# A change to a kernel

A Trainium2 kernel in raw Bass. Each change is traced through the code before it is run; then its result is given, and at the end why.

## The inputs

From the reference program:

~~~python
D_MODEL = 1024
BATCH = 1
SEQ = 256
DEPTH = 2
N_A_LAYERS = DEPTH // 2
N_B_LAYERS = DEPTH - N_A_LAYERS
MLSTM_HEADS = 4
MLSTM_INNER = 2 * D_MODEL
MLSTM_HEAD_DIM = MLSTM_INNER // MLSTM_HEADS
CONV_WIDTH = 4
MLSTM_CHUNK = 128
ATTN_HEADS = 16
ATTN_HEAD_DIM = D_MODEL // ATTN_HEADS
MOBA_BLOCK = 256
MOBA_TOPK = 3
MOBA_QCHUNK = 32
N_EXPERTS = 16
N_GROUPS = 4
EXPERTS_PER_GROUP = N_EXPERTS // N_GROUPS
MOE_TOPK = 2
D_FF_EXPERT = 512
MOE_ROW_BLOCK = 256
DEEPNORM_ALPHA = (2.0 * DEPTH) ** 0.25
DEEPNORM_BETA = (8.0 * DEPTH) ** -0.25
LN_EPS = 1e-5
N_MOD_PER_LAYER = 6
D_FF = 2816
FFN_RESID = 0.5
EPS = 1e-6
GM_WIDTH = 512
GM_GROUPS = 4
GM_GROUP_DIM = GM_WIDTH // GM_GROUPS
GM_CHUNK = 128
MLA_HEADS = 8
MLA_Q_RANK = 384
MLA_KV_RANK = 256
MLA_NOPE = 64
MLA_ROPE = 32
MLA_QK_DIM = MLA_NOPE + MLA_ROPE
MLA_V = 64
MLA_WIDTH = MLA_HEADS * MLA_V
ROPE_THETA = 10000.0
Q_BLOCK = 128
SSD_HEADS = 8
SSD_HEAD_DIM = 64
SSD_INNER = SSD_HEADS * SSD_HEAD_DIM
SSD_GROUPS = 2
def setup_inputs(seed=0):
    out = dict(first_inputs(seed))
    for name, value in second_inputs(seed + 1).items():
        if name != "x":
            out[name + "_2"] = value
    return out
def setup_inputs(seed=0):
    import zlib
    import numpy as np
    out = dict(_drawn_inputs(seed))
    spreads = {}
    factors = {'a_gn_g': 8.0,
     'a_skip': 8.0,
     'gm_v_norm_2': 7.39,
     'mla_q_norm_2': 8.0,
     'mla_kv_norm_2': 5.56,
     'mla_q_gain_2': 8.0,
     'mla_k_gain_2': 8.0,
     'ssd_conv_b_2': 3.019}
    for name, (base, spread) in spreads.items():
        noise = np.random.default_rng([zlib.crc32(name.encode()), seed]).standard_normal(out[name].shape)
        drawn = base * np.exp(spread * noise) if base else spread * noise
        out[name] = __import__('jax').numpy.asarray(drawn.astype(out[name].dtype))
    for name, factor in factors.items():
        out[name] = (out[name] * factor).astype(out[name].dtype)
    return out
~~~

## The kernel

This version passes the check below. Parts that the changes do not touch are left out, as marked.

~~~python
from contextlib import ExitStack
import numpy as np
import concourse.bass as bass
from concourse import mybir
F32 = mybir.dt.float32
F32R = mybir.dt.float32r
I32 = mybir.dt.int32
ALU = mybir.AluOpType
ACT = mybir.ActivationFunctionType
AX = mybir.AxisListType
P = 128
T = 256
TT = T // P
D = 1024
DC = D // P
DEPTH = 2
# ... lines 17 to 33 left out
FF = 2816
# ... lines 35 to 55 left out
WSLOTS = 4
# ... lines 57 to 64 left out
HB = 128
SLOTS = 64
PAIRS = NE // 2
# ... lines 68 to 71 left out
BODY = 4
STEPS = FF // HB
WBUFS = 3
# ... lines 75 to 85 left out
class Signal:
    def __init__(self, sem):
        self.sem, self.seen = sem, {}
    def upto(self, who, n=1):
        self.seen[who] = self.seen.get(who, 0) + n
        return self.seen[who]
def build(nc, A, out):
    ctx = ExitStack()
    with ctx:
        def sb(name, shape, dt=F32):
            return ctx.enter_context(nc.sbuf_tensor(name, shape, dt))
# ... lines 97 to 102 stand in the diff
            pass
        x_hi = sb("x_hi", [P, DC, T])
        with nc.sbuf_tensor("ada_parts", [P, DC * T], F32) as ada_parts:
            pass
        x_lo = sb("x_lo", [P, DC, T])
        with nc.sbuf_tensor("SQ", [P, DC, T], F32) as SQ:
# ... lines 109 to 111 left out
        ident = sb("ident", [P, P])
# ... lines 113 to 138 left out
        eps_rms = sb("eps_rms", [P, 1])
        one_c = sb("one_c", [P, 1])
        nrm = sb("nrm", [P, 2, T])
        sm = sb("sm", [P, 540])
        with nc.sbuf_tensor("arena", [P, 18904], F32) as arena:
            pass
        with ExitStack() as overlay:
            def part(name, shape):
                return overlay.enter_context(nc.sbuf_tensor(name, shape, F32))
# ... lines 148 to 151 left out
        with ExitStack() as overlay:
            wt_mix = [part(name, [P, 2, DC * P]) for name in ("wx_hi", "wx_lo")]
        with ExitStack() as overlay:
            part("before_w_in", [P, 12336])
# ... lines 156 to 163 stand in the diff
        sg = sb("sg", [P, 2, T])
        bank = [ctx.enter_context(nc.psum_tensor(f"bank{i}", [P, 512], F32)) for i in range(4)]
        yacc = [ctx.enter_context(nc.psum_tensor(f"yacc{i}", [P, 512], F32)) for i in range(4)]
        def ysum(m):
            return yacc[m // 2][:, (m % 2) * T:(m % 2 + 1) * T]
        def view(off, *shape, parts=P):
            n = int(np.prod(shape))
            v = arena[0:parts, off:off + n]
            if len(shape) == 2:
                return v.rearrange("p (a b) -> p a b", a=shape[0])
            if len(shape) == 3:
                return v.rearrange("p (a b c) -> p a b c", a=shape[0], b=shape[1])
            return v
        col = {}
        for t, rows in enumerate(TABLE):
# ... lines 179 to 182 left out
        def vec(name, i):
            t, r = col[name]
            return pcol[:, t, r + i:r + i + 1]
# ... lines 186 to 192 left out
        bank_full = [sem(f"bank_full{i}") for i in range(4)]
        bank_drained = [sem(f"bank_drained{i}") for i in range(4)]
# ... lines 195 to 198 left out
        out_landed = sem("out_landed")
# ... lines 200 to 206 left out
        x_ready = Signal(sem("x_ready"))
        sum_ready = Signal(sem("sum_ready"))
        centered = Signal(sem("centered"))
        squared = Signal(sem("squared"))
# ... lines 211 to 223 left out
        hsq_ready = Signal(sem("hsq_ready"))
        router_exp = Signal(sem("router_exp"))
# ... lines 226 to 234 stand in the diff
        y0_summed = sem("y0_summed")
        y1_summed = sem("y1_summed")
        sum_done = sem("sum_done")
        part_scattered = sem("part_scattered")
        normed = Signal(sem("normed"))
        wt_hi_ready, wt_lo_ready = sem("wt_hi_ready"), sem("wt_lo_ready")
        x_hi_ready, x_lo_ready = Signal(sem("x_hi_ready")), Signal(sem("x_lo_ready"))
# ... lines 242 to 250 left out
        down_done = Signal(sem("down_done"))
# ... lines 252 to 275 left out
        uses = {}
        freed = []
        tags = []
        def bank_of(name):
            return bank[uses[name] % 4]
        def full(name):
            k = uses[name]
            return bank_full[k % 4], k // 4 + 1
        def drained(name):
            k = uses[name]
            return bank_drained[k % 4], k // 4 + 1
# ... lines 287 to 295 left out
        def pair_drained(l, i, odd, step):
            b, n = pair_use(l, i, odd, step)
            return bank_drained[b], n + 1
        def pair_bank(l, i, odd, step):
            return bank[pair_use(l, i, odd, step)[0]]
        def pair_drain_sem(l, i, odd, step):
            return bank_drained[pair_use(l, i, odd, step)[0]]
# ... lines 303 to 309 left out
                pair(PAIRS // 2 - 1, odd)
# ... lines 311 to 321 stand in the diff
            tiles = [(f"m{l}.{tag}{m}", f"m{l}.{unit}", DC, cols, m % 4)
                     for tag, unit, cols, ms in (("cq", "cq", QR, range(3)), ("ckv", "ckv", KVR + ROPE, range(2)),
                                                 ("xbc", "xbc0", 512, range(4)), ("xbc", "xbc1", 512 + SH, range(4, 8)),
                                                 ("u", "u", GMW, range(4)), ("z", "z", SI, range(4))) for m in ms]
            split[f"mix{l}"] = first, tiles
            first += len(tiles)
            tiles = []
# ... lines 329 to 335 stand in the diff
        xin = view(512, TT, D)
# ... lines 337 to 393 left out
        Ph = [view(O2 + 3072 + 512 * i, TT, T) for i in range(2)]
# ... lines 395 to 401 stand in the diff
            mm = nc.tensor.matmul
            def fill(name):
                k = len(uses)
                uses[name] = k
                if k >= 4:
                    pe.wait_ge(bank_drained[k % 4], k // 4)
                return bank[k % 4]
            def filled(name, ins):
                ins.then_inc(bank_full[uses[name] % 4], 1)
# ... lines 411 to 427 left out
            def part_product(phase, q, hi, lo, fresh=False):
                first, tiles = split[phase]
                name, _, n, _, _ = tiles[q]
                b = fill(name)
                for i, (w, x) in enumerate(((0, hi), (1, hi), (0, lo))):
                    if i < 2:
                        pe.wait_ge((wt_hi_ready, wt_lo_ready)[i], first + q + 1)
                    w = part_tile(w, phase, q)
                    for k in range(n):
                        if fresh and i != 1:
                            ready = x_lo_ready if i else x_hi_ready
                            pe.wait_ge(ready.sem, ready.upto("pe"))
# ... lines 440 to 445 stand in the diff
                b = fill(name)
                for k in range(n):
                    if fresh is not None:
                        pe.wait_ge(fresh.sem, fresh.upto("pe"))
                    if moved is not None:
                        pe.wait_ge(*drained(f"{moved}{k}"))
                    last = mm(b[:, 0:T], ones[:, :], src[:, k, :], start=(k == 0), stop=(k == n - 1))
                filled(name, last)
# ... lines 454 to 601 left out
                head_out(h)
# ... lines 603 to 642 stand in the diff
                    down(0, j, first=(j == 0))
                with pe.Fori(1, turns) as i:
                    for j in range(BODY):
                        up(i, j + 1)
                        down(i, j)
                for j in range(rest):
# ... lines 649 to 656 stand in the diff
            def routing(l):
                b = fill(f"logits{l}")
# ... lines 659 to 883 left out
            layer_norm("ln10")
# ... lines 885 to 894 stand in the diff
                def token_major(name, i, w, src, n):
                    b = fill(name)
                    for k in range(w.shape[1]):
# ... lines 898 to 1015 left out
                for n in range(NB):
                    for hf in range(2):
                        weights(f"{t}g{n}.{hf}", wait=False)
# ... lines 1019 to 1025 left out
                    for m in range(DC):
                        part_product(f"merge{l}", q, y_hi, y_lo)
                        q += 1
                for hf in range(2):
# ... lines 1030 to 1046 stand in the diff
        def _(act):
            f = nc.scalar.activation
            def evac(name, dst, src=None, func=ACT.Copy, last=True, **kw):
                act.wait_ge(*full(name))
                ins = f(dst, bank_of(name)[0:dst.shape[0], 0:T] if src is None else src, func, **kw)
                if last:
                    ins.then_inc(drain_sem(name), 1)
            for t, rows in enumerate(TABLE):
# ... lines 1055 to 1059 left out
                if t == 0:
# ... lines 1061 to 1063 left out
                    f(cT[:, :, :], pcol[:, t_c, r_c:r_c + DC].unsqueeze(2).broadcast_to([P, DC, 32]), ACT.Silu).then_inc(c_ready, 1)
# ... lines 1065 to 1069 left out
            def conv_silu(m, dst, bias, n):
                act.wait_ge(conv_summed.sem, conv_summed.upto("act"))
                f(dst[:, m, :], dst[:, m, :], ACT.Silu, bias=vec(bias, n)).then_inc(conv_ready.sem, 1)
            def high(phase, q):
                first, tiles = split[phase]
                if q >= len(tiles):
                    return
                u = tags.index(tiles[q][1])
# ... lines 1078 to 1084 stand in the diff
                f(x_hi[:, k, :].bitcast(F32R), H[:, k, :], ACT.Copy).then_inc(x_hi_ready.sem, 1)
            for q in range(WBUFS):
                high("w_in", q)
# ... lines 1088 to 1136 left out
            def squares(fresh, moved=None):
                for k in range(DC):
                    if moved is None:
                        act.wait_ge(fresh.sem, fresh.upto("act"))
                    else:
                        act.wait_ge(*drained(f"{moved}{k}"))
                    f(SQ[:, k, :], X[:, k, :], ACT.Square).then_inc(squared.sem, 1)
            def layer_norm(tag, outs):
                squares(centered)
                evac(f"{tag}.var", nrm[:, 0, :], func=ACT.Sqrt, scale=1.0 / D, bias=eps_ln[:, :])
                for n, (dst, ready) in enumerate(outs):
                    for k in range(DC):
# ... lines 1149 to 1157 stand in the diff
                for n in range(2 * TT):
                    i, half = divmod(n, 2)
                    evac(f"ht{l}.{n}", Htok[:, i, :, half * (P // 2):(half + 1) * (P // 2)],
                         bank_of(f"ht{l}.{n}")[:, :].rearrange("p (c k) -> p k c", k=DC))
            def moe(l):
# ... lines 1163 to 1177 left out
                with act.If(flag > 0):
                    act.wait_ge(over_filled[l], 1)
                    f(gT, bank[0][0:NE, 0:T], ACT.Copy).then_inc(over_moved[l], 1)
# ... lines 1181 to 1183 left out
                            .then_inc(over_moved[l], 1)
                    with act.Fori(0, NE) as e:
# ... lines 1186 to 1192 stand in the diff
                    act.wait_ge(w_landed[u % WSLOTS], i * 48 + 48 * (u // WSLOTS + 1))
# ... lines 1194 to 1217 stand in the diff
                    step(0, j)
                with act.Fori(1, turns) as i:
# ... lines 1220 to 1260 left out
            attention("moba", AH, oa, projected)
            layer_norm("ln10", [(H, h_ready)])
# ... lines 1263 to 1276 stand in the diff
                    high(f"mix{l}", m + 2)
# ... lines 1278 to 1358 left out
                for n in range(NB):
                    for m in range(DC):
# ... lines 1361 to 1363 left out
                        if m == 0:
# ... lines 1365 to 1371 left out
                            if n:
                                act.wait_ge(*full(f"{t}br{n - 1}.{DC - 1}"))
                            f(y_hi[:, :, :].bitcast(F32R), (yA, yB, yC)[n], ACT.Copy).then_inc(y_hi_ready.sem, 1)
                    for m in range(DC):
                        high(f"merge{l}", q + WBUFS)
                        q += 1
                        if n == NB - 1:
                            act.wait_ge(merged_ready.sem, merged_ready.upto("act"))
                            f(x_hi[:, m, :].bitcast(F32R), merged[:, m, :], ACT.Copy).then_inc(x_hi_ready.sem, 1)
# ... lines 1381 to 1391 stand in the diff
            tt, ts, stt = v.tensor_tensor, v.tensor_scalar, v.scalar_tensor_tensor
            steps = [0]
            def link(ins):
                ins.then_inc(dve_steps, 1)
                steps[0] += 1
                dve.wait_ge(dve_steps, steps[0])
            def moved(name, ins):
                ins.then_inc(drain_sem(name), 1)
            def rows(ap, n):
                return ap.unsqueeze(1).broadcast_to([ap.shape[0], n, ap.shape[1]])
# ... lines 1402 to 1412 left out
            def finish_ada(n0, n1):
# ... lines 1414 to 1418 left out
                for g in range(0, 4 * ADA_UNITS, 3 * DC):
                    first, end = max(g + DC, c0), min(g + 3 * DC, c1)
# ... lines 1421 to 1441 left out
            def low(phase, q):
                first, tiles = split[phase]
                if q < len(tiles):
                    dve.wait_ge(wt_hi_ready, first + q + 1)
                    tt(part_tile(1, phase, q).bitcast(F32R), raw_tile(phase, q), part_tile(0, phase, q),
                       ALU.subtract).then_inc(wt_lo_ready, 1)
# ... lines 1448 to 1558 left out
            def layer_norm(tag, layer, s, outs=()):
# ... lines 1560 to 1602 left out
                for m in range(DC):
                    last = ts(X[:, m, :], X[:, m, :], lnv[:, 5, m:m + 1], None, ALU.add)
# ... lines 1605 to 1617 stand in the diff
                gate, e, selp = s3(0, TT, NE), s3(32, TT, NE), s3(200, TT, NE)
                top, tot = sm[:, 192:194], sm[:, 194:196]
                dve.wait_ge(*full(f"logits{l}"))
# ... lines 1621 to 1667 left out
            def moe(l):
# ... lines 1669 to 1678 left out
                def pair(i, odd):
                    last_pair = isinstance(i, int) and 2 * i + odd == PAIRS - 1
                    if not last_pair:
                        first = isinstance(i, int) and 2 * i + odd == 0
# ... lines 1683 to 1691 left out
                    v.tensor_copy(S_e, pair_bank(l, i, odd, "S")[:, 0:T]).then_inc(pair_drain_sem(l, i, odd, "S"), 1)
# ... lines 1693 to 1695 left out
                    v.tensor_copy(ye[:, 0:512], pair_bank(l, i, odd, "d0")[:, :]) \
                        .then_inc(pair_drain_sem(l, i, odd, "d0"), 1)
# ... lines 1698 to 1700 left out
                with dve.If(flag > 0):
                    blocks = FE // HB
                    dve.wait_ge(over_moved[l], NE // 2 + 1)
                    with dve.Fori(0, NE) as e:
                        for n in range(blocks):
                            dve.wait_ge(over_silu[l], e * blocks + n + 1)
                            tt(sgw_o, sg_o, gbc[:, bass.ds(e, 1), :].rearrange("p a t -> p (a t)"), ALU.mult) \
                                .then_inc(over_scaled[l], 1)
# ... lines 1709 to 1715 stand in the diff
                    tt(w_lo[:, j % 2, part, :].bitcast(F32R),
# ... lines 1717 to 1730 stand in the diff
                        for part in range(2):
# ... lines 1732 to 1744 stand in the diff
                    step(0, j)
# ... lines 1746 to 1750 left out
            def attention(tag, heads, score):
# ... lines 1752 to 1754 left out
                def scores(h):
                    name, c, S = f"{tag}.s{h}", 64 + 8 * (h % 2), Ss[h % 2]
                    dve.wait_ge(*full(name))
# ... lines 1758 to 1804 left out
            layer_norm("ln10", 1, 0, [(H, *modulation(1, 1), h_ready)])
# ... lines 1806 to 1826 stand in the diff
                dve.wait_ge(pad_cleared.sem, pad_cleared.upto("dve"))
                x8, a8, u8 = sm[:, 128:144], sm[:, 144:160], sm[:, 160:176]
                dtv, da = sm[:, 416:432].rearrange("p (i h) -> p i h", i=TT), sm[:, 432:448].rearrange("p (i h) -> p i h", i=TT)
                for name, src, n, gain, r in (("cq", cq, 3, "qn", 0), ("ckv", ckv, 2, "kvn", 1)):
                    dve.wait_ge(*drained(f"{t}{name}ms"))
# ... lines 1832 to 1935 left out
                for n in range(NB):
# ... lines 1937 to 1943 left out
                    for m in range(DC):
                        name, gate = f"{t}br{n}.{m}", sig[n % 2][:, m, :]
                        dve.wait_ge(*full(name))
# ... lines 1947 to 1956 left out
                        low(f"merge{l}", q + WBUFS)
# ... lines 1958 to 1970 stand in the diff
            def slot_free(u):
                if u >= WSLOTS:
                    sp.wait_ge(*freed[u - WSLOTS])
            def load(tag, *pieces):
# ... lines 1975 to 1979 left out
                for n, (src, k) in enumerate(pieces):
                    cols = src.shape[1]
# ... lines 1982 to 1987 left out
            def swiglu(tag, sources):
                u0, d0 = nxt[0], freed[nxt[0]][1] - 1
                assert tags[u0] == f"{tag}.0"
                def step(i, j):
                    u = (u0 + j) % WSLOTS
                    wg, wu, wd = sources(i, j)
                    o = DC * HB
                    for n, src in enumerate((wg, wu)):
                        sp.dma_start(wring[:, u, n * o:(n + 1) * o].rearrange("p (k n) -> p k n", k=DC), src) \
                            .then_inc(w_landed[u], 16)
                    sp.dma_start(wring[:, u, 2 * o:2 * o + D], wd).then_inc(w_landed[u], 16)
                turns, rest = swiglu_turns(STEPS)
                for j in range(BODY):
                    slot_free(u0 + j)
                    step(0, j)
                with sp.Fori(1, turns) as i:
                    for j in range(BODY):
                        sp.wait_ge(w_lo_ready[2], i * BODY + (d0 + j + 1 - BODY))
                        step(i, j)
                for j in range(rest):
                    sp.wait_ge(w_lo_ready[2], turns * BODY + d0 + j + 1 - BODY)
                    step(turns, j)
                nxt[0] += STEPS
# ... lines 2011 to 2087 left out
            for n in range(2):
                cols = slice(n * 512, (n + 1) * 512)
# ... lines 2090 to 2093 left out
            for l in range(DEPTH):
# ... lines 2095 to 2107 left out
                    load(f"{t}br{n}", (A["w_branch_2"][l, n], 4))
                for hf in range(2):
# ... lines 2110 to 2120 stand in the diff
            n_steps = [0]
            def link(ins):
                ins.then_inc(pool_steps, 1)
                n_steps[0] += 1
                pool.wait_ge(pool_steps, n_steps[0])
# ... lines 2126 to 2148 left out
            g.affine_select(out=alibi[:, :, :], in_=alibi[:, :, :], compare_op=ALU.is_ge, fill=NEG, **r_less_c)
            g.iota(slot_no[:, :], pattern=[[1, SLOTS]], base=1, channel_multiplier=0,
                   allow_small_or_imprecise_dtypes=True).then_inc(consts_made, 1)
            for l in range(DEPTH):
                first, tiles = split[f"mix{l}"]
                for q in range(len(tiles)):
                    pool.wait_ge(wt_hi_ready, first + q + 1)
                    g.tensor_tensor(part_tile(1, f"mix{l}", q).bitcast(F32R), raw_tile(f"mix{l}", q),
                                    part_tile(0, f"mix{l}", q), ALU.subtract).then_inc(wt_lo_ready, 1)
_INS = ['x', 'c', 'w_ada', 'b_ada', 'ln_g', 'ln_b', 'a_w_in', 'a_conv_w', 'a_conv_b', 'a_wq', 'a_wk', 'a_wv', 'a_w_if',
# ... lines 2159 to 2178 left out
~~~

## The check

Each version is built for the chip and then run in the instruction-level simulator with its race detector on. The run must end, and the outputs must be finite and agree with the reference within bounds. A version can fail by a data race, a semaphore race, a deadlock, NaN or inf, wrong values, a read of memory that it has not written, or a refusal by the build. The simulator fills memory that was never written with NaN and refuses most reads of bytes that still belong to an earlier tile.

## Change 1, to the kernel above

~~~diff
--- before.py
+++ after.py
@@ -97,6 +97,8 @@
         def sem(name):
             return ctx.enter_context(nc.semaphore(name))
         wring = sb("wring", [P, WSLOTS, WCOLS])
+        with nc.sbuf_tensor("Xt", [P, TT, D], F32) as Xt:
+            pass
         X = sb("X", [P, DC, T])
         H = sb("H", [P, DC, T])
         with nc.sbuf_tensor("H2", [P, DC, T], F32) as H2:
@@ -156,8 +158,7 @@
             wt_w_in = [part(name, [P, WBUFS, DC * P]) for name in ("wi_hi", "wi_lo")]
         w_hi = sb("w_hi", [P, 2, 3, DC * HB])
         w_lo = sb("w_lo", [P, 2, 3, DC * HB])
-        h_hi = sb("h_hi", [P, DC, T])
-        h_lo = sb("h_lo", [P, DC, T])
+        h_split = sb("h_split", [P, DC, 2, T])
         hid_hi = sb("hid_hi", [P, 2, T])
         hid_lo = sb("hid_lo", [P, 2, T])
         hid = sb("hid", [P, T])
@@ -226,9 +227,17 @@
         route_ready = Signal(sem("route_ready"))
         silu_ready = Signal(sem("silu_ready"))
         h_mix_ready = Signal(sem("h_mix_ready"))
-        h_ffn_ready = Signal(sem("h_ffn_ready"))
         h_hi_ready = Signal(sem("h_hi_ready"))
-        h_lo_ready = Signal(sem("h_lo_ready"))
+        xt_ready = sem("xt_ready")
+        squares_summed = Signal(sem("squares_summed"))
+        std_ready = Signal(sem("std_ready"))
+        rstd_ready = Signal(sem("rstd_ready"))
+        rows_scaled = Signal(sem("rows_scaled"))
+        rbc_ready = Signal(sem("rbc_ready"))
+        right_ready = sem("right_ready")
+        gate_ready = sem("gate_ready")
+        hid_split = sem("hid_split")
+        o_summed = sem("o_summed")
         w_hi_ready, w_lo_ready = ([sem(f"{name}_{part}_ready") for name in ("gate", "up", "down")]
                                   for part in ("hi", "lo"))
         hid_ready = sem("hid_ready")
@@ -311,11 +320,20 @@
         split = {}
         def raw_tile(phase, q):
             _, tag, k, cols, m = split[phase][1][q]
+            if k == 2:
+                o = m * 2 * cols
+                return wring[:, tags.index(tag) % WSLOTS, o:o + 2 * cols].rearrange("p (k n) -> p k n", k=2)
             return wring[:, tags.index(tag) % WSLOTS, 0:k * cols].rearrange("p (k n) -> p k n", k=k)[:, :, m * P:(m + 1) * P]
         def part_tile(lo, phase, q):
-            k = split[phase][1][q][2]
+            k, cols = split[phase][1][q][2:4]
+            n = cols if k == 2 else P
             w = (wt_w_in if phase == "w_in" else wt_mix if "mix" in phase else wt_merge)[lo]
-            return w[:, q % w.shape[1], 0:k * P].rearrange("p (k n) -> p k n", k=k)
+            return w[:, q % w.shape[1], 0:k * n].rearrange("p (k n) -> p k n", k=k)
+        def tile_done(phase, q):
+            name, _, k, _, m = split[phase][1][q]
+            if k == 2:
+                return o_summed, DC * int(phase[-1]) + q - (len(split[phase][1]) - DC) + 1
+            return full(name)
         split["w_in"] = 0, [(f"w_in{m}", f"a_w_in{m // 4}", DC, 512, m % 4) for m in range(2 * DIC)]
         first = 2 * DIC
         for l in range(DEPTH):
@@ -329,7 +347,7 @@
             for n in range(NB):
                 tiles += [(f"m{l}.g{n}.{m}", f"m{l}.g{n}.{m // 4}", DC, 512, m % 4) for m in range(DC)]
                 tiles += [(f"m{l}.br{n}.{m}", f"m{l}.br{n}", 4, D, m) for m in range(DC)]
-            tiles += [(f"m{l}.o{m}", f"m{l}.o{m // 4}", DC, 512, m % 4) for m in range(DC)]
+            tiles += [(f"m{l}.o{m}", f"m{l}.o{m // 4}", 2, 512, m % 4) for m in range(DC)]
             split[f"merge{l}"] = first, tiles
             first += len(tiles)
         prow = view(0, 4, P)
@@ -395,7 +413,16 @@
         CB = [view(O2 + 4096 + 512 * i, TT, T) for i in range(SG)]
         sig = [view(14400 + 2048 * i, DC, T) for i in range(2)]
         merged = view(3072, DC, T)
-        xo = view(0, TT, D)
+        right = H2[:, 0:2, :]
+        scaled = H2[:, 2:4, :]
+        squared_x = [SQ[:, 4 * i:4 * i + 4, :].rearrange("p a t -> p (a t)") for i in range(TT)]
+        x_ss, x_std, x_rstd = sm[:, 532:534], sm[:, 534:536], sm[:, 536:538]
+        row_scale = nrm[:, 0, :]
+        def x_piece(phase, n):
+            if phase == 0:
+                return full_drained[f"xt{n}"]
+            return xt_ready, 4 * (phase - 1) + n + 1
+        full_drained = {}
         block = ctx.enter_context(nc.Block())
         @block.tensor
         def _(pe):
@@ -440,6 +467,22 @@
                         last = mm(b[:, 0:T], w[:, k, :].bitcast(F32R), x[:, k, :].bitcast(F32R),
                                   start=(i + k == 0), stop=(i == 2 and k == n - 1))
                 filled(name, last)
+            def out_product(l, q, hf, m):
+                phase = f"merge{l}"
+                pe.wait_ge(wt_hi_ready, split[phase][0] + q + 1)
+                pe.wait_ge(wt_lo_ready, split[phase][0] + q + 1)
+                w_hi, w_lo = (part_tile(lo, phase, q) for lo in range(2))
+                for a in range(2):
+                    k = 2 * m + a
+                    if hf == 0:
+                        pe.wait_ge(x_hi_ready.sem, x_hi_ready.upto("pe"))
+                        pe.wait_ge(x_lo_ready.sem, x_lo_ready.upto("pe"))
+                    for i in range(TT):
+                        for n, (x, w) in enumerate(((x_hi, w_hi), (x_hi, w_lo), (x_lo, w_hi))):
+                            last = mm(yacc[2 * hf + i][:, :], x[:, k, i * P:(i + 1) * P].bitcast(F32R),
+                                      w[:, a, :].bitcast(F32R), start=(k == n == 0), stop=(k == DC - 1 and n == 2),
+                                      skip_group_check=True)
+                last.then_inc(o_summed, 1)
             def split_by(phase, q):
                 freed[-1] = wt_lo_ready, split[phase][0] + q + 1
             def column_sums(name, src, n, fresh=None, moved=None):
@@ -603,40 +646,80 @@
             def layer_norm(tag):
                 column_sums(f"{tag}.mean", X, DC, sum_ready)
                 column_sums(f"{tag}.var", SQ, DC, squared)
-            def rms_norm(tag):
-                column_sums(f"{tag}.ms", SQ, DC, squared)
+            def turn_tokens():
+                pe.wait_ge(x_ready.sem, x_ready.upto("pe", DC))
+                for n in range(4):
+                    hf, i = divmod(n, 2)
+                    b = fill(f"xt{n}")
+                    for m in range(4):
+                        last = nc.tensor.transpose(b[:, m * P:(m + 1) * P], X[:, 4 * hf + m, i * P:(i + 1) * P], ident[:, :])
+                    filled(f"xt{n}", last)
+                    full_drained[f"xt{n}"] = drained(f"xt{n}")
+            def turn_features(tag, phase):
+                for kk in range(DC // 2):
+                    if kk % 2 == 0:
+                        for i in range(TT):
+                            pe.wait_ge(*x_piece(phase, kk + i))
+                    b = fill(f"{tag}.x{kk}")
+                    for a in range(2):
+                        for i in range(TT):
+                            o = a * T + i * P
+                            k = 2 * kk + a
+                            last = nc.tensor.transpose(b[:, o:o + P], Xt[:, i, k * P:(k + 1) * P], ident[:, :])
+                    filled(f"{tag}.x{kk}", last)
+            def scale_rows():
+                pe.wait_ge(rstd_ready.sem, rstd_ready.upto("pe"))
+                for i in range(TT):
+                    last = mm(yacc[0][:, i * P:(i + 1) * P], x_rstd[:, i:i + 1].broadcast_to([P, P]), ident[:, :],
+                              start=True, stop=True)
+                last.then_inc(rows_scaled.sem, 1)
             def swiglu(tag):
                 u0, k0, d0 = len(tags), len(uses), down_done.upto("base", 0)
                 def r(ap):
                     return ap.bitcast(F32R)
                 def up(i, j, fresh=False):
-                    k = k0 + j
-                    pe.wait_ge(bank_drained[k % 4], i * (BODY // 4) + k // 4)
-                    b = bank[k % 4]
                     for g in range(2):
-                        for n, (w, x) in enumerate(((w_hi, h_hi), (w_lo, h_hi), (w_hi, h_lo))):
-                            if n < 2:
-                                pe.wait_ge((w_hi_ready, w_lo_ready)[n][g], i * BODY + (d0 + j + 1))
+                        k = k0 + 2 * j + g
+                        pe.wait_ge(bank_drained[k % 4], i * (2 * BODY // 4) + k // 4)
+                        b = bank[k % 4]
+                        pe.wait_ge(w_hi_ready[g], i * BODY + (d0 + j + 1))
+                        pe.wait_ge(w_lo_ready[g], i * BODY + (d0 + j + 1))
+                        def whole(c, start, stop):
+                            return mm(b[:, :], r(w_hi[:, j % 2, g, c * HB:(c + 1) * HB]),
+                                      r(h_split[:, c, :, :].rearrange("p a t -> p (a t)")), start=start, stop=stop,
+                                      skip_group_check=True)
+                        def left(c, start, stop):
+                            return mm(b[:, 0:T], r(w_lo[:, j % 2, g, c * HB:(c + 1) * HB]), r(h_split[:, c, 0, :]),
+                                      start=start, stop=stop, skip_group_check=True)
+                        if fresh:
                             for c in range(DC):
-                                if fresh and g == 0 and n != 1:
-                                    part = h_lo_ready if n else h_hi_ready
-                                    pe.wait_ge(part.sem, part.upto("pe"))
-                                last = mm(b[:, g * T:(g + 1) * T], r(w[:, j % 2, g, c * HB:(c + 1) * HB]), r(x[:, c, :]),
-                                          start=(n + c == 0), stop=(n == 2 and c == DC - 1))
-                    last.then_inc(bank_full[k % 4], 1)
+                                if g == 0:
+                                    pe.wait_ge(h_hi_ready.sem, h_hi_ready.upto("pe"))
+                                left(c, c == 0, False)
+                            for c in range(DC):
+                                if g == 0 and c % 2 == 0:
+                                    pe.wait_ge(*drained(f"{tag}.x{c // 2}"))
+                                last = whole(c, False, c == DC - 1)
+                        else:
+                            for c in range(DC):
+                                whole(c, c == 0, False)
+                                last = left(c, False, c == DC - 1)
+                        last.then_inc(bank_full[k % 4], 1)
                 def down(i, j, first=False, final=False):
                     for ready in (w_hi_ready, w_lo_ready):
                         pe.wait_ge(ready[2], i * BODY + (d0 + j + 1))
                     pe.wait_ge(hid_ready, i * BODY + (d0 + j + 1))
-                    for m in range(DC):
-                        if final and m and m % 2 == 0:
+                    for y in range(4):
+                        hf, t = divmod(y, 2)
+                        if final and y:
                             last.then_inc(sum_done, 1)
                         for n, (w, x) in enumerate(((w_hi, hid_hi), (w_lo, hid_hi), (w_hi, hid_lo))):
-                            last = mm(ysum(m), r(w[:, j % 2, 2, m * P:(m + 1) * P]), r(x[:, j % 2, :]),
-                                      start=first and m % 2 == 0 and n == 0, stop=final and m % 2 == 1 and n == 2,
-                                      skip_group_check=True)
+                            last = mm(yacc[y][:, :], r(x[:, j % 2, t * P:(t + 1) * P]),
+                                      r(w[:, j % 2, 2, hf * 512:(hf + 1) * 512]), start=first and n == 0,
+                                      stop=final and n == 2, skip_group_check=True)
                     last.then_inc(down_done.sem, 1)
                 up(0, 0, True)
+                scale_rows()
                 turns, rest = divmod(STEPS - 1, BODY)
                 for j in range(BODY):
                     up(0, j + 1)
@@ -649,8 +732,9 @@
                     up(turns, j + 1)
                     down(turns, j)
                 down(turns, rest, final=True)
+                for s in range(2 * STEPS):
+                    uses[f"{tag}.{s}"] = k0 + s
                 for s in range(STEPS):
-                    uses[f"{tag}.{s}"] = k0 + s
                     tags.append(f"{tag}.{s}")
                     freed.append((w_lo_ready[2], d0 + s + 1))
                 down_done.upto("base", STEPS)
@@ -885,10 +969,12 @@
             routing(1)
             moe(1)
             layer_norm("ln11")
+            turn_tokens()
             for l in range(DEPTH):
-                rms_norm(f"f1{l}")
+                turn_features(f"f1{l}", 3 * l)
                 swiglu(f"f1{l}")
-                rms_norm(f"mx{l}")
+                turn_features(f"mx{l}", 3 * l + 1)
+                scale_rows()
                 t = f"m{l}."
                 def unit(tag, k, n):
                     return weights(t + tag)[:, 0:k * n].rearrange("p (k n) -> p k n", k=k)
@@ -1030,17 +1116,10 @@
                     weights(f"{t}o{hf}", wait=False)
                     split_by(f"merge{l}", q + 3)
                     for m in range(4):
-                        part_product(f"merge{l}", q, x_hi, x_lo, hf + m == 0)
+                        out_product(l, q, hf, m)
                         q += 1
-                rms_norm(f"f2{l}")
+                turn_features(f"f2{l}", 3 * l + 2)
                 swiglu(f"f2{l}")
-            pe.wait_ge(x_ready.sem, DC * (1 + 2 * DEPTH))
-            for i in range(TT):
-                for hf in range(2):
-                    b = fill(f"out{i}.{hf}")
-                    for m in range(4):
-                        last = nc.tensor.transpose(b[:, m * P:(m + 1) * P], X[:, 4 * hf + m, i * P:(i + 1) * P], ident[:, :])
-                    filled(f"out{i}.{hf}", last)
         def swiglu_turns(steps):
             return divmod(steps, BODY)
         @block.scalar
@@ -1078,7 +1157,7 @@
                 act.wait_ge(w_landed[u % WSLOTS], 48 * (u // WSLOTS + 1))
                 bufs = 2 if "mix" in phase else WBUFS
                 if q >= bufs:
-                    act.wait_ge(*full(tiles[q - bufs][0]))
+                    act.wait_ge(*tile_done(phase, q - bufs))
                 f(part_tile(0, phase, q).bitcast(F32R), raw_tile(phase, q), ACT.Copy).then_inc(wt_hi_ready, 1)
             for k in range(DC):
                 act.wait_ge(h_ready.sem, h_ready.upto("act"))
@@ -1149,9 +1228,17 @@
                         act.wait_ge(normed.sem, normed.upto("act"))
                         offset = lnv[:, 2 * n + 1, k:k + 1] if dst is not X else vec("ln_b", (2 * DEPTH - 1) * DC + k)
                         f(dst[:, k, :], dst[:, k, :], ACT.Identity, bias=offset).then_inc(ready.sem, 1)
-            def rms_norm(tag, moved=None):
-                squares(x_ready, moved)
-                evac(f"{tag}.ms", nrm[:, 0, :], func=ACT.Sqrt, scale=1.0 / D, bias=eps_rms[:, :])
+            def token_scale(phase):
+                for i in range(TT):
+                    for hf in range(2):
+                        act.wait_ge(*x_piece(phase, 2 * hf + i))
+                    last = f(squared_x[i], Xt[:, i, :], ACT.Square, accum_out=x_ss[:, i:i + 1])
+                last.then_inc(squares_summed.sem, 1)
+                act.wait_ge(squares_summed.sem, squares_summed.upto("act"))
+                f(x_std, x_ss, ACT.Sqrt, scale=1.0 / D, bias=eps_rms[:, :]).then_inc(std_ready.sem, 1)
+            def scale_rows():
+                act.wait_ge(rows_scaled.sem, rows_scaled.upto("act"))
+                f(row_scale, yacc[0][:, 0:T], ACT.Copy).then_inc(rbc_ready.sem, 1)
             def routing(l):
                 act.wait_ge(*drained(f"logits{l}"))
                 f(sm[:, 32:64], sm[:, 32:64], ACT.Exp).then_inc(router_exp.sem, 1)
@@ -1186,7 +1273,7 @@
                         for n in range(FE // HB):
                             act.wait_ge(over_up[l], e * (FE // HB) + n + 1)
                             f(sg_o, bank[1][:, 0:T], ACT.Silu).then_inc(over_silu[l], 1)
-            def swiglu(tag, n):
+            def swiglu(tag, n, gain, l, phase):
                 k0, d0, u0 = uses[f"{tag}.0"], n * STEPS, tags.index(f"{tag}.0")
                 def high(i, j, part):
                     u = u0 + j
@@ -1194,24 +1281,33 @@
                     f(w_hi[:, j % 2, part, :].bitcast(F32R), wring[:, u % WSLOTS, part * DC * HB:(part + 1) * DC * HB],
                       ACT.Copy).then_inc(w_hi_ready[part], 1)
                 def step(i, j, ahead=2):
-                    k = k0 + j
-                    act.wait_ge(bank_full[k % 4], i + k // 4 + 1)
-                    f(sg[:, j % 2, :], bank[k % 4][:, 0:T], ACT.Silu).then_inc(silu_ready.sem, 1)
-                    if ahead == 2:
-                        for part in range(2):
-                            high(i, j + 2, part)
+                    first = isinstance(i, int) and i == j == 0
+                    for g in range(2):
+                        k = k0 + 2 * j + g
+                        act.wait_ge(bank_full[k % 4], i * (2 * BODY // 4) + k // 4 + 1)
+                        if not first:
+                            act.wait_ge(bank_drained[(k - 2) % 4], i * (2 * BODY // 4) + (k - 2) // 4 + 1)
+                        f(right[:, g, :], bank[k % 4][:, T:2 * T], ACT.Copy).then_inc(right_ready, 1)
+                        if first and g == 0:
+                            scale_rows()
+                        if ahead == 2:
+                            high(i, j + 2, g)
+                    act.wait_ge(gate_ready, i * BODY + (d0 + j + 1))
+                    f(sg[:, j % 2, :], scaled[:, 0, :], ACT.Silu).then_inc(silu_ready.sem, 1)
                     if ahead >= 1:
-                        if not (isinstance(i, int) and i == j == 0):
+                        if not first:
                             act.wait_ge(down_done.sem, i * BODY + (d0 + j))
                         high(i, j + 1, 2)
-                high(0, 0, 0)
-                for k in range(DC):
-                    act.wait_ge(h_ffn_ready.sem, h_ffn_ready.upto("act"))
-                    f(h_hi[:, k, :].bitcast(F32R), H[:, k, :], ACT.Copy).then_inc(h_hi_ready.sem, 1)
-                    if k == 3:
-                        high(0, 0, 1)
-                high(0, 1, 0)
-                high(0, 1, 1)
+                for j in range(2):
+                    for part in range(2):
+                        high(0, j, part)
+                for kk in range(DC // 2):
+                    act.wait_ge(*full(f"{tag}.x{kk}"))
+                    for a in range(2):
+                        k = 2 * kk + a
+                        f(h_split[:, k, 0, :].bitcast(F32R), bank_of(f"{tag}.x{kk}")[:, a * T:(a + 1) * T], ACT.Copy,
+                          scale=vec(gain, l * DC + k)).then_inc(h_hi_ready.sem, 1)
+                token_scale(phase)
                 high(0, 0, 2)
                 turns, rest = swiglu_turns(STEPS)
                 for j in range(BODY):
@@ -1263,14 +1359,21 @@
             routing(1)
             moe(1)
             layer_norm("ln11", [(X, x_ready)])
+            act.wait_ge(*full("xt3"))
+            for n in range(4):
+                hf, i = divmod(n, 2)
+                evac(f"xt{n}", Xt[:, i, hf * 512:(hf + 1) * 512], bank_of(f"xt{n}")[:, :])
             for l in range(DEPTH):
-                rms_norm(f"f1{l}")
-                swiglu(f"f1{l}", 2 * l)
-                rms_norm(f"mx{l}")
+                swiglu(f"f1{l}", 2 * l, "ffn1", l, 3 * l)
                 t = f"m{l}."
                 high(f"mix{l}", 0)
+                token_scale(3 * l + 1)
+                scale_rows()
                 for k in range(DC):
-                    act.wait_ge(h_mix_ready.sem, h_mix_ready.upto("act"))
+                    if k % 2 == 0:
+                        act.wait_ge(h_mix_ready.sem, h_mix_ready.upto("act"))
+                    else:
+                        act.wait_ge(*drained(f"mx{l}.x{k // 2}"))
                     f(x_hi[:, k, :].bitcast(F32R), H[:, k, :], ACT.Copy).then_inc(x_hi_ready.sem, 1)
                 high(f"mix{l}", 1)
                 for m in range(3):
@@ -1381,11 +1484,7 @@
                 for m in range(DC):
                     high(f"merge{l}", q + WBUFS)
                     q += 1
-                rms_norm(f"f2{l}", f"{t}o")
-                swiglu(f"f2{l}", 2 * l + 1)
-            for i in range(TT):
-                for hf in range(2):
-                    evac(f"out{i}.{hf}", xo[:, i, hf * 512:(hf + 1) * 512], bank_of(f"out{i}.{hf}")[:, :])
+                swiglu(f"f2{l}", 2 * l + 1, "ffn2", l, 3 * l + 2)
         @block.vector
         def _(dve):
             v = nc.vector
@@ -1605,13 +1704,9 @@
                 link(last)
             def modulation(layer, s):
                 return (layer * 2 + s) * 3 * DC, ((layer * 2 + s) * 3 + 1) * DC
-            def rms_norm(tag, gain, l, ready):
-                dve.wait_ge(*drained(f"{tag}.ms"))
-                link(v.reciprocal(nrm[:, 0, :], nrm[:, 0, :]))
-                for k in range(DC):
-                    stt(H[:, k, :], X[:, k, :], vec(gain, l * DC + k), nrm[:, 0, :], ALU.mult, ALU.mult) \
-                        .then_inc(ready.sem, 1)
-                dve.wait_ge(ready.sem, ready.upto("dve", DC))
+            def token_rstd():
+                dve.wait_ge(std_ready.sem, std_ready.upto("dve"))
+                v.reciprocal(x_rstd, x_std).then_inc(rstd_ready.sem, 1)
             def routing(l):
                 def s3(a, n, m):
                     return sm[:, a:a + n * m].rearrange("p (n m) -> p n m", n=n)
@@ -1709,7 +1804,7 @@
                             dve.wait_ge(over_scaled[l], e * blocks + n + 1)
                             tt(hid_o, sgw_o, bank[1][:, T:2 * T], ALU.mult).then_inc(over_hid[l], 1)
                     dve.wait_ge(over_down[l], NE * blocks)
-            def swiglu(tag, n):
+            def swiglu(tag, n, gain, l, ahead):
                 k0, d0, u0 = uses[f"{tag}.0"], n * STEPS, tags.index(f"{tag}.0")
                 def low(i, j, part):
                     dve.wait_ge(w_hi_ready[part], i * BODY + (d0 + j + 1))
@@ -1717,14 +1812,24 @@
                        wring[:, (u0 + j) % WSLOTS, part * DC * HB:(part + 1) * DC * HB], w_hi[:, j % 2, part, :],
                        ALU.subtract).then_inc(w_lo_ready[part], 1)
                 def step(i, j, ahead=2):
-                    k = k0 + j
+                    first = isinstance(i, int) and i == j == 0
+                    for g in range(2):
+                        k = k0 + 2 * j + g
+                        dve.wait_ge(right_ready, i * (2 * BODY) + (2 * (d0 + j) + g + 1))
+                        tt(scaled[:, g, :], bank[k % 4][:, 0:T], right[:, g, :], ALU.add).then_inc(bank_drained[k % 4], 1)
+                    for g in range(2):
+                        k = k0 + 2 * j + g
+                        dve.wait_ge(bank_drained[k % 4], i * (2 * BODY // 4) + k // 4 + 1)
+                    if first:
+                        dve.wait_ge(rbc_ready.sem, rbc_ready.upto("dve"))
+                    tt(scaled, scaled, rows(row_scale, 2), ALU.mult).then_inc(gate_ready, 1)
+                    dve.wait_ge(gate_ready, i * BODY + (d0 + j + 1))
                     dve.wait_ge(silu_ready.sem, i * BODY + (d0 + j + 1))
-                    if not (isinstance(i, int) and i == j == 0):
+                    if not first:
                         dve.wait_ge(hid_ready, i * BODY + (d0 + j))
-                    up = bank[k % 4][:, T:2 * T]
-                    tt(hid[:, :], sg[:, j % 2, :], up, ALU.mult)
-                    tt(hid_hi[:, j % 2, :].bitcast(F32R), sg[:, j % 2, :], up, ALU.mult).then_inc(bank_drained[k % 4], 1)
-                    dve.wait_ge(bank_drained[k % 4], i + k // 4 + 1)
+                    tt(hid[:, :], sg[:, j % 2, :], scaled[:, 1, :], ALU.mult)
+                    tt(hid_hi[:, j % 2, :].bitcast(F32R), sg[:, j % 2, :], scaled[:, 1, :], ALU.mult).then_inc(hid_split, 1)
+                    dve.wait_ge(hid_split, i * BODY + (d0 + j + 1))
                     tt(hid_lo[:, j % 2, :].bitcast(F32R), hid[:, :], hid_hi[:, j % 2, :], ALU.subtract) \
                         .then_inc(hid_ready, 1)
                     if ahead == 2:
@@ -1732,13 +1837,19 @@
                             low(i, j + 2, part)
                     if ahead >= 1:
                         low(i, j + 1, 2)
-                low(0, 0, 0)
-                for k in range(DC):
-                    dve.wait_ge(h_hi_ready.sem, h_hi_ready.upto("dve"))
-                    tt(h_lo[:, k, :].bitcast(F32R), H[:, k, :], h_hi[:, k, :], ALU.subtract).then_inc(h_lo_ready.sem, 1)
-                low(0, 0, 1)
-                low(0, 1, 0)
-                low(0, 1, 1)
+                if ahead:
+                    for j in range(2):
+                        for part in range(2):
+                            low(0, j, part)
+                    return
+                for kk in range(DC // 2):
+                    for a in range(2):
+                        k = 2 * kk + a
+                        dve.wait_ge(h_hi_ready.sem, h_hi_ready.upto("dve"))
+                        last = stt(h_split[:, k, 1, :].bitcast(F32R), bank_of(f"{tag}.x{kk}")[:, a * T:(a + 1) * T],
+                                   vec(gain, l * DC + k), h_split[:, k, 0, :], ALU.mult, ALU.subtract)
+                    moved(f"{tag}.x{kk}", last)
+                token_rstd()
                 low(0, 0, 2)
                 turns, rest = swiglu_turns(STEPS)
                 for j in range(BODY):
@@ -1806,21 +1917,41 @@
             routing(1)
             moe(1)
             layer_norm("ln11", 1, 1)
-            done = [0]
-            def half_step(tag):
-                swiglu(tag, done[0] // STEPS)
-                done[0] += STEPS
-                for m in range(DC):
-                    if m < DC - 2:
-                        dve.wait_ge(sum_done, (done[0] // STEPS - 1) * (DC // 2 - 1) + m // 2 + 1)
+            halves = [(f"f{i + 1}{l}", 2 * l + i, f"ffn{i + 1}", l) for l in range(DEPTH) for i in range(2)]
+            def ffn_weights(n):
+                swiglu(*halves[n], True)
+            def half_step(n):
+                swiglu(*halves[n], False)
+                if n % 2 and n + 1 < len(halves):
+                    ffn_weights(n + 1)
+                for y in range(4):
+                    hf, i = divmod(y, 2)
+                    if y < 3:
+                        dve.wait_ge(sum_done, 3 * n + y + 1)
                     else:
-                        dve.wait_ge(down_done.sem, done[0])
-                    stt(X[:, m, :], ysum(m), 0.5, X[:, m, :], ALU.mult, ALU.add).then_inc(x_ready.sem, 1)
+                        dve.wait_ge(down_done.sem, (n + 1) * STEPS)
+                    x = Xt[:, i, hf * 512:(hf + 1) * 512]
+                    stt(x, yacc[y][:, :], 0.5, x, ALU.mult, ALU.add).then_inc(xt_ready, 1)
+            ffn_weights(0)
             for l in range(DEPTH):
-                rms_norm(f"f1{l}", "ffn1", l, h_ffn_ready)
-                half_step(f"f1{l}")
-                rms_norm(f"mx{l}", "mix", l, h_mix_ready)
+                half_step(2 * l)
+                token_rstd()
+                dve.wait_ge(rbc_ready.sem, rbc_ready.upto("dve"))
                 for k in range(DC):
+                    kk, a = divmod(k, 2)
+                    name = f"mx{l}.x{kk}"
+                    dve.wait_ge(*full(name))
+                    last = stt(H[:, k, :], bank_of(name)[:, a * T:(a + 1) * T], vec("mix", l * DC + k), row_scale,
+                               ALU.mult, ALU.mult)
+                    if a:
+                        moved(name, last)
+                    else:
+                        last.then_inc(h_mix_ready.sem, 1)
+                for k in range(DC):
+                    if k % 2 == 0:
+                        dve.wait_ge(h_mix_ready.sem, h_mix_ready.upto("dve"))
+                    else:
+                        dve.wait_ge(*drained(f"mx{l}.x{k // 2}"))
                     x_low(H, k)
                 t = f"m{l}."
                 v.memset(xb[:, :, 0:PAD], 0.0).then_inc(pad_cleared.sem, 1)
@@ -1958,13 +2089,18 @@
                         q += 1
                         if n == NB - 1:
                             x_low(merged, m)
-                for m in range(DC):
-                    dve.wait_ge(*full(f"{t}o{m}"))
-                    moved(f"{t}o{m}", tt(X[:, m, :], bank_of(f"{t}o{m}")[:, 0:T], X[:, m, :], ALU.add))
+                def add_out(hf):
+                    for i in range(TT):
+                        dve.wait_ge(o_summed, DC * l + 4 * (hf + 1))
+                        x = Xt[:, i, hf * 512:(hf + 1) * 512]
+                        tt(x, yacc[2 * hf + i][:, :], x, ALU.add).then_inc(xt_ready, 1)
+                for m in range(DC - WBUFS):
                     low(f"merge{l}", q + WBUFS)
                     q += 1
-                rms_norm(f"f2{l}", "ffn2", l, h_ffn_ready)
-                half_step(f"f2{l}")
+                add_out(0)
+                ffn_weights(2 * l + 1)
+                add_out(1)
+                half_step(2 * l + 1)
         @block.sync
         def _(sp):
             nxt = [0]
@@ -2110,11 +2246,12 @@
                     load(f"{t}o{hf}", (A["w_out_2"][l][:, hf * 512:(hf + 1) * 512], DC))
                 swiglu(f"f2{l}", ffn(A["ffn2_w_in_2"][l], A["ffn2_w_out_2"][l]))
             assert nxt[0] == len(tags)
-            for i in range(TT):
-                for hf in range(2):
-                    sp.wait_ge(*drained(f"out{i}.{hf}"))
-            sp.dma_start(out[0].rearrange("(i p) d -> p i d", p=P), xo).then_inc(out_landed, 16)
-            sp.wait_ge(out_landed, 16)
+            for n in range(4):
+                hf, i = divmod(n, 2)
+                sp.wait_ge(*x_piece(3 * DEPTH, n))
+                sp.dma_start(out[0][i * P:(i + 1) * P, hf * 512:(hf + 1) * 512], Xt[:, i, hf * 512:(hf + 1) * 512]) \
+                    .then_inc(out_landed, 16)
+            sp.wait_ge(out_landed, 4 * 16)
         @block.gpsimd
         def _(pool):
             g = nc.gpsimd
~~~

### Trace

1. The hunks, in order.
 - `Xt` is opened and closed just before `X`, so it takes X's 2048 floats per partition. `h_split` replaces `h_hi`/`h_lo` at equal size.
 - New semaphores. `raw_tile`/`part_tile`/`tile_done` gain a k == 2 form for the `o` tiles.
 - `xo` goes. `right`/`scaled` sit in H2, `squared_x` in SQ, statistics in sm 532:538, `row_scale` in nrm.
 - PE: `out_product` into yacc, `turn_tokens`, `turn_features`, `scale_rows`, `up` with two banks per step, `down` token-major.
 - ACT: `tile_done`, `token_scale`, `scale_rows`, a new `step`, early `high`, and `high(f"mix{l}", 0)` now ahead of `token_scale`.
 - DVE: `token_rstd`, a new step, `ffn_weights`, `half_step`, `add_out`.
 - SP: four output DMAs.

2. Can writing Xt over X destroy data still to be read? ACT does `act.wait_ge(*full("xt3"))` before any evacuation. Matmuls complete in program order on TensorE, so all four groups of transposes have read X by then. Closed.

3. `xt_ready` counts. Each of six phases adds 4. `x_piece(phase, n)` asks for 4(phase-1)+n+1: phase 1 asks 1..4 and phase 6 asks 21..24, against a total of 24. Pieces are made in the order hf0 i0, hf0 i1, hf1 i0, hf1 i1, which is n = 2*hf+i. `turn_features` at kk=0 takes n=0,1 and at kk=2 takes n=2,3. These agree.

4. `o` tiles. `raw_tile` reads columns m*1024..+1024 as [2, 512], rows k=2m and 2m+1 of a k-major slot. `part_tile` uses 2*512 = 1024 = DC*P floats. `tile_done` gives 8l + m + 1, matching one `o_summed` per `out_product`. The hf==0 waits consume 8 x_hi and 8 x_lo signals, as before. `low` runs DC-WBUFS = 5 times, tiles 3..7; ACT's last three calls return. No fault here.

5. PSUM starts. In the fresh `up`, `left(0)` has start=True and clears the bank's bits, so `whole(0)` adds on the left half and overwrites on the right half, which is the wanted result. `start=(k == n == 0)` is true once per yacc bank. `scale_rows` writes yacc[0] only after all four pieces were awaited in `turn_features`. `down(0,0)` overwrites it after `hid_ready`, which follows `rbc_ready`. In order.

6. Bank counts in `up`: 8 fills per turn of 4 steps give 2 per bank, matching `i * (2 * BODY // 4)`. A trip at i=1, j=0, g=0 asks for 2 more drains than i=0. DVE increments once per bank use. No deadlock appears: up(0,0), right copies, `scale_rows` on rstd, `rbc_ready`, gate, silu, hid, down.

7. First feature split of swiglu. Do ACT and DVE read one bank together? ACT does, for a = 0 and 1, `f(h_split[:, k, 0, :]..., bank_of(f"{tag}.x{kk}")[:, a * T:(a + 1) * T]...).then_inc(h_hi_ready.sem, 1)`. DVE waits one `h_hi_ready` per k, then reads `bank_of(f"{tag}.x{kk}")[:, a * T:...]`. At k=0 DVE may read columns 0:256 while ACT goes straight on to columns 256:512 of the same bank and the same partitions. Nothing orders DVE's a=0 read against ACT's a=1 read. The Trainium skill's PSUM page states that two engines on one bank and quadrant at once collide, reads against reads and disjoint columns included. This hazard is real on the chip; whether the detector counts two reads is not shown.

8. Aliases of the arena. `arena` is closed, each overlay is closed, and then `w_hi = sb(...)` takes the same base. So `w_hi` [2,3,1024] is floats 0..6143: w_hi[0, gate] 0..1023, w_hi[0, up] 1024..2047, w_hi[0, down] 2048..3071. `wt_mix` also starts at the base: wx_hi 0..2047, wx_lo 2048..4095. So wx_lo slot 0 is exactly w_hi[0, down].

9. Is that slot free when mix tile 0 is split? STEPS = 22. The down weights of step 20 live in slot 20 % 2 = 0, and PE reads them in `down(20)`. PE's tail order is up(20), down(19), up(21), down(20), down(21). ACT's last step, j=21 with ahead=0, waits for bank_full of up(21), which precedes down(20), and for `gate_ready`. With ahead=0 there is no `down_done` wait. The last such wait, at step 20, asks for d0+20, which covers down(0..19).

10. ACT then goes directly to `high(f"mix{l}", 0)`. Its waits are `w_landed`, whose load was freed by `w_lo_ready[2]` of an earlier step, and none on down_done. Its own write, 0..1023, is w_hi[0, gate], read last by up(20), so that write is ordered. But it raises wt_hi_ready to first+1.

11. The gpsimd queue does `pool.wait_ge(wt_hi_ready, first + q + 1)` and then writes `part_tile(1, "mix0", 0)`, floats 2048..3071, with no other wait. PE may still be in the twelve 512-column matmuls of down(20) that read `w_hi[:, 0, 2, ...]` there. The removed `rms_norm(f"mx{l}")` on ACT stood before this `high` and waited for x_ready, which follows `sum_done`/`down_done`; it used to order the pair. Could DVE's gate(21) cover it? DVE's step 21 waits only right_ready, bank_drained and its own counters, none behind down(20). The write and the read are unordered.

12. f2 start: the early `high(0, j, part)` and `low` now run while out tiles 5..7 may still be in use. The placement of `wt_merge` is left out, so no finding rests on it. The four output DMAs wait per piece and then for 64, which matches.

13. Ranking. The PSUM overlap of step 7 comes first in the run. The Pool write over live down weights at the first f1-to-mix handover is met next and is a plain write against a read with no ordering path. Both are accesses that nothing orders, so the forecast is a data race.

Verdict before the run: it fails with a data race (chance of passing: 13 in 100).

### Result

The version failed with a data race.

~~~text
PsumBankConflict: PSUM bank conflict (core 0): DVE READ(bank1) and the earlier Activation READ(bank1) both use PSUM bank 1, partitions 0-31, and nothing orders them: the earlier instruction is Activation instruction #460 and engine DVE is only synchronized with Activation instructions through #459.
Prior Instruction I-12001 : ACT Activation out=[dt.float32r@h_split_set+512:[[4096, 128], [1, 256]]] in=[dt.float32@bank1_set+256:[[512, 128], [1, 256]], 0, dt.float32@pcol_set+305:[[512, 128], [1, 1]], 0] func=ActivationFunctionType.Copy  update:S[h_hi_ready]++1
Current Instruction I-15526 : DVE TensorScalarPtr wait:S[h_hi_ready]>=1 out=[dt.float32r@h_split_set+256:[[4096, 128], [1, 256]]] in=[dt.float32@bank1_set:[[512, 128], [1, 256]], dt.float32@pcol_set+304:[[512, 128], [1, 1]], dt.float32@h_split_set:[[4096, 128], [1, 256]]] op0=AluOpType.mult reverse0=False op1=AluOpType.subtract reverse1=False apply_transpose=False is_tensor_scalar_addr=False is_scalar_tensor_tensor=True is_tensor_tensor_scan=False negate_second_output=False 
~~~

## Trying a fix

Step 7 found this fault: DVE I-15526 needs only `S[h_hi_ready]>=1`, so its read of `bank1` is unordered against I-12001, the second ACT copy, Activation #460. DVE must await both copies of a pair. Steps 8 to 11 hold too: tile 0 of `mix` needs a wait for `down(20)`.

~~~diff
--- before.py
+++ after.py
@@ -1367,4 +1367,5 @@
                 swiglu(f"f1{l}", 2 * l, "ffn1", l, 3 * l)
                 t = f"m{l}."
+                act.wait_ge(down_done.sem, (2 * l + 1) * STEPS - 1)
                 high(f"mix{l}", 0)
                 token_scale(3 * l + 1)
@@ -1844,7 +1845,7 @@
                     return
                 for kk in range(DC // 2):
+                    dve.wait_ge(h_hi_ready.sem, h_hi_ready.upto("dve", 2))
                     for a in range(2):
                         k = 2 * kk + a
-                        dve.wait_ge(h_hi_ready.sem, h_hi_ready.upto("dve"))
                         last = stt(h_split[:, k, 1, :].bitcast(F32R), bank_of(f"{tag}.x{kk}")[:, a * T:(a + 1) * T],
                                    vec(gain, l * DC + k), h_split[:, k, 0, :], ALU.mult, ALU.subtract)
~~~

DVE now enters a bank after both ACT reads, and ACT moves on to another bank, so no pair meets. The total of `h_hi_ready` waits stays 8. The wait on `down_done` asks for 21 and 65, after `down(20)` of each first half, and PE reaches it without `mix`, so no deadlock arises. The open risk is the left-out place of `wt_merge` against the early weights of `f2`, or another hidden fault. Chance of passing: 62 in 100.

The patched version read memory that it had not written, or went out of bounds.

~~~text
RuntimeError: Attempt to read data for sbuf tensor wm_hi (id: 53) accessed memory that's potentially conflicting with
  - w_lo (line 96, 
~~~

### A second try, on top of the first

The first fault is gone, and another that it hid now shows. The message is cut after `w_lo (line 96, `; it says that a read of `wm_hi` met bytes conflicting with `w_lo`. `wm_hi` is likely the high half of `wt_merge`, laid over `w_lo`; its place is left out. `ffn_weights(2 * l + 1)` stands before `add_out(1)`. It follows only `o_summed` at `DC * l + 4`, so its `low` writes `w_lo` while `out_product` has yet to read tiles 4 to 7. ACT's early `high` of `f2` has waited only for `tile_done` of tile 4. A repair must put both behind all eight products. One ACT wait before `swiglu` of `f2` does: every such `low` waits for `w_hi_ready`, which ACT raises afterwards. Moving `ffn_weights` alone would leave `high` unguarded.

~~~diff
--- before.py
+++ after.py
@@ -1486,4 +1486,5 @@
                     high(f"merge{l}", q + WBUFS)
                     q += 1
+                act.wait_ge(o_summed, DC * (l + 1))
                 swiglu(f"f2{l}", 2 * l + 1, "ffn2", l, 3 * l + 2)
         @block.vector
~~~

`o_summed` reaches 8 and 16 once PE has read the last `o` tile, so ACT's `high` and then DVE's `low` write freed bytes. No cycle forms: PE needs nothing from ACT or DVE for tiles 4 to 7 beyond splits already issued, and `yacc[2]` and `yacc[3]` await no drain by `add_out(0)`. The remaining risk is an overlap in left-out lines or a value bound that no run has reached yet. Chance of passing: 72 in 100.

The patched version passed the check.

The run confirms that no fault found by the check remains; it was not run on a chip. The guard orders more than shown necessary, giving up the overlap of early `f2` splits with the last products. "A repair must put both" is unproven: the message shows only that `wm_hi` conflicts with `w_lo`, while the early `high` writes `w_hi`. Whether `w_hi` also overlaps the merge buffers rests on left-out lines. "tiles 4 to 7" should be 5 to 7: `low` follows `w_hi_ready`, raised after `tile_done` of tile 4. The `down_done` hunk was not tested alone.

## Why change 1 failed

The Trainium skill's PSUM page gives the deciding rule: two engines on one bank and quadrant at once conflict, reads against reads and disjoint columns included. Before the change DVE formed `h_lo` from `H` and `h_hi`, both outside PSUM, so one count per k was enough.

The second fault has another rule: a buffer laid over another may be written only after the last reader of the old bytes. Before the change ACT's `rms_norm(f"f2{l}", f"{t}o")` waited for all eight `o` banks to be drained, which put every `f2` split behind the products.

A chip would be at risk too: the Trainium skill says reads against reads of two engines on one bank and quadrant raise `PSUM_COLLISION` and mostly return wrong data when they overlap in time (not run).

The trace in hindsight. The forecast was right. Step 7 decided it; the message settles its open doubt whether the detector counts two reads. Step 11 has one false count: "the twelve 512-column matmuls of down(20) that read `w_hi[:, 0, 2, ...]`". Of the 4 × 3 = 12 matmuls, the `(w_lo, hid_hi)` one in each group reads `w_lo`, so eight read `w_hi`. Its list of the waits in DVE's step 21 also omits `silu_ready`, which is not behind down(20) either. Its conclusion still follows from the printed waits. The first try closes that gap with `act.wait_ge(down_done.sem, (2 * l + 1) * STEPS - 1)`, 21 for l=0, which covers down(0) to down(20). No run reported that fault. Step 12 saw that the early `f2` splits run beside out tiles 5 to 7 but left the overlap open, since the placement of `wt_merge` is left out; the first try's run then reported `wm_hi` against `w_lo`.

To carry over. When one engine hands halves of a PSUM bank to another by a semaphore per half, check that each access of one engine to that bank and quadrant is ordered before or after each access of the other, even if both only read and the columns differ. When a normalisation pass is removed or weight splits are moved ahead of it, check which writers into overlaid buffers relied on its waits.
